# A change to a kernel

A Trainium2 kernel in raw Bass. Each change is traced through the code before it is run; then its result is given, and at the end why.

## The inputs

From the reference program:

~~~python
D_MODEL = 2048
BATCH = 1
SEQ = 512
DEPTH = 1
Q_BLOCK = 128
HEAD_WIDTH = 128
MLA_HEADS = (D_MODEL // 2) // HEAD_WIDTH
MLA_NOPE_DIM = 128
MLA_ROPE_DIM = 64
MLA_V_DIM = 128
MLA_QK_DIM = MLA_NOPE_DIM + MLA_ROPE_DIM
MLA_Q_RANK = 768
MLA_KV_RANK = 512
MLA_WIDTH = MLA_HEADS * MLA_V_DIM
FOX_HEADS = (D_MODEL // 2) // HEAD_WIDTH
FOX_HEAD_DIM = HEAD_WIDTH
FOX_WIDTH = FOX_HEADS * FOX_HEAD_DIM
D_MIX = MLA_WIDTH + FOX_WIDTH
ROPE_THETA = 10000.0
NORM_EPS = 1e-6
IN_SPLITS = (MLA_Q_RANK, MLA_KV_RANK, MLA_ROPE_DIM, MLA_WIDTH,
             FOX_WIDTH, FOX_WIDTH, FOX_WIDTH, FOX_HEADS, FOX_WIDTH)
D_IN = (MLA_Q_RANK + MLA_KV_RANK + MLA_ROPE_DIM + MLA_WIDTH
        + 4 * FOX_WIDTH + FOX_HEADS)
D_MIX_2 = D_MODEL
RMS_EPS = 1e-6
NEG_INF = -1e30
TINY = 1e-30
WIDTH_A = D_MIX_2 // 2
HEAD_DIM_A = 128
N_HEADS_A = WIDTH_A // HEAD_DIM_A
N_KV_A = 2
GROUP_A = N_HEADS_A // N_KV_A
KV_A = N_KV_A * HEAD_DIM_A
CMP_BLOCK = 32
CMP_STRIDE = 16
CMP_HIDDEN = 256
def setup_inputs(seed=0):
    out = dict(first_inputs(seed))
    for name, value in second_inputs(seed + 1).items():
        if name != "x":
            out[name + "_2"] = value
    return out
def setup_inputs(seed=0):
    import zlib
    import numpy as np
    out = dict(_drawn_inputs(seed))
    spreads = {}
    factors = {'g_q_latent': 8.0,
     'g_kv_latent': 7.053,
     'g_post': 4.019,
     'cmp_k_w1_2': 3.95,
     'cmp_k_w2_2': 3.97,
     'cmp_k_pos_2': 8.0,
     'cmp_v_pos_2': 6.965,
     'sinks_2': 27.795,
     'norm_g_2': 8.0,
     'final_g_2': 32.801}
    for name, (base, spread) in spreads.items():
        noise = np.random.default_rng([zlib.crc32(name.encode()), seed]).standard_normal(out[name].shape)
        drawn = base * np.exp(spread * noise) if base else spread * noise
        out[name] = __import__('jax').numpy.asarray(drawn.astype(out[name].dtype))
    for name, factor in factors.items():
        out[name] = (out[name] * factor).astype(out[name].dtype)
    return out
~~~

## The kernel

This version passes the check below. Parts that the changes do not touch are left out, as marked.

~~~python
import math
from contextlib import ExitStack
import concourse.bass as bass
from concourse import mybir
import numpy as np
F32 = mybir.dt.float32
F32R = mybir.dt.float32r
BF16 = mybir.dt.bfloat16
I32 = mybir.dt.int32
ALU = mybir.AluOpType
ACT = mybir.ActivationFunctionType
AX = mybir.AxisListType
S = 512
P = 128
NQ = S // P
D = 2048
KT = D // P
QR_T, KV_T = 6, 4
NHEAD = 8
NPAIR = 8
NCMP, JB = 31, 32
EPS = 1e-6
NEG = -1e30
# ... lines 24 to 29 stand in the diff
U_LAT = U_GATE + 12
# ... lines 31 to 37 stand in the diff
U_Q0 = U_GA + 2
U_W2 = U_Q0 + 2
U_A = U_W2 + 3
U_KVB = U_A + 4 * (NHEAD - 1)
U_B = U_KVB + 4
U_OUT2 = U_B + 4 * NPAIR
U_END = U_OUT2 + 32
# ... lines 45 to 48 left out
N_MLA = N_G6 + 2
N_OUT1 = N_MLA + 28
N_CMPIN = N_OUT1 + 16
# ... lines 52 to 63 left out
BANDED = 896
# ... lines 65 to 70 left out
TOKENS = (slice(0, 256), slice(256, 512))
# ... lines 72 to 75 left out
class At:
    def __init__(self, base, lap=0, per=0):
        self.base, self.lap, self.per = base, lap, per
    def __call__(self, more=0):
        return self.base + more + self.lap * self.per if self.per else self.base + more
    def on(self, more):
        return At(self.base + more, self.lap, self.per)
    def slot(self):
# ... lines 84 to 93 stand in the diff
        _build(nc, t, ctx)
def _build(nc, d, ctx):
    base = -(-nc.sbuf_base // 32) * 32
    arena = nc.sbuf_usable_end - base
    at = {"next": base}
    def place(name, shape, dtype=F32, offset=None):
        size = int(np.prod(shape[1:])) * (2 if dtype == BF16 else 4)
        if offset is None:
            offset = at["next"]
            at["next"] = offset + -(-size // 32) * 32
        at[name] = offset
        assert offset + size <= base + arena, (name, offset + size - base - arena)
        return nc.alloc_sbuf_tensor_at(name, shape, dtype, offset=offset)
    raw = [place(f"raw{s}", [P, 1024]) for s in range(SLOTS)]
    wh = [place(f"wh{s}", [P, 1024], F32R) for s in range(SLOTS)]
    wl = [place(f"wl{s}", [P, 1024], F32R) for s in range(SLOTS)]
    xh = place("xh", [P, KT, S], F32R)
    xl = place("xl", [P, KT, S], F32R)
    o = place("o", [P, KT, S])
    rb = place("rb", [P, S])
    y = place("y", [P, S])
    yv = place("yv", [P, S])
    e_t = place("e_t", [P, S])
    gate = place("gate", [P, S])
    prob = place("prob", [P, 2 * BANDED])
    pth = place("pth", [P, 2 * BANDED], F32R)
    ptl = place("ptl", [P, 2 * BANDED], F32R)
    ident = place("ident", [P, P])
    ones = place("ones", [P, P])
# ... lines 123 to 131 left out
    stage = at["next"]
    acc = place("acc", [P, S], offset=at["prob"])
# ... lines 134 to 136 left out
    def pair(name, shape, offset=None):
# ... lines 138 to 154 left out
    cum = place("cum", [NHEAD, S], offset=at["prob"] + 5120)
    lf = pair("lf", [P, NQ, NHEAD], offset=at["pth"])
    zf = place("zf", [P, 3, 32], offset=at["prob"])
    ang = [e_t, y, gate]
# ... lines 159 to 164 left out
    qr = [place("qr_a", [P, S], F32R), place("qr_b", [P, S], F32R)]
    cosq, sinq = place("cosq", [P, S]), place("sinq", [P, S])
    rkv = place("rkv", [P, S], offset=at["prob"] + 5120)
    rq = place("rq", [P, S], offset=at["gate"])
# ... lines 169 to 174 stand in the diff
    cos2 = place("cos2", [P, S])
    sin2 = place("sin2", [P, S])
    vcp = place("vcp", [96, 2, P], F32R)
    gat = place("gat", [P, NQ, 24])
    kv0 = at["next"]
    def group_kv(g, where):
        def both(name, shape, first, second):
            return place(name + "_h", shape, F32R, first), place(name + "_l", shape, F32R, second)
        end = where + 4352
        last = at["ptl"] + 5120 if g else end + 10240
        ksx = both(f"ks{g}", [P, 32 + S], where, where + 2176)
        return {"ksx": ksx, "kc": [part[:, 0:32] for part in ksx], "ks": [part[:, 32:32 + S] for part in ksx],
                "kw": both(f"kw{g}", [P, S], end, end + 2048),
                "vs": both(f"vs{g}", [P, NQ, P], end + 4096, end + 6144),
# ... lines 189 to 195 left out
    blk = place("blk", [P, JB // 2, 64], offset=kv0 + 16640)
# ... lines 197 to 205 left out
    oh = [place("oh0", [P, KT, 256], offset=kv0 + 4096), place("oh1", [P, KT, 256], offset=at["xh"])]
# ... lines 207 to 214 left out
        return cvec[:, cv[name][0] + j:cv[name][0] + j + w]
    def bank(name):
        return ctx.enter_context(nc.psum_tensor(name, [P, S], F32))
# ... lines 218 to 223 stand in the diff
    raw_full = [sem(f"raw_full{s}") for s in range(SLOTS)]
    w_hi, w_lo, w_used = sem("w_hi"), sem("w_lo"), sem("w_used")
    cvec_in, consts_in, x_in = sem("cvec_in"), sem("consts_in"), [sem(f"x_in{i}") for i in range(9)]
    pos_in, tri_in, tab2_in = sem("pos_in"), sem("tri_in"), sem("tab2_in")
    x_hi, x_lo, sq_done, sq_used = sem("x_hi"), sem("x_lo"), sem("sq_done"), sem("sq_used")
    acc_ready, sum_done, ms_done, rs_done, rb_done = (sem("acc_ready"), sem("sum_done"), sem("ms_done"),
                                                      sem("rs_done"), sem("rb_done"))
    y_done, ev_act, r_done = sem("y_done"), sem("ev_act"), sem("r_done")
    vt_done = sem("vt_done")
    s_done, nm_done, p_exp, p_norm = sem("s_done"), sem("nm_done"), sem("p_exp"), sem("p_norm")
    pn_tile, pn_head = sem("pn_tile"), sem("pn_head")
    inv_done, p_wide = sem("inv_done"), sem("p_wide")
    pt_done, pt_hi, pt_lo, pv_done, o_done = (sem("pt_done"), sem("pt_hi"), sem("pt_lo"), sem("pv_done"),
                                              sem("o_done"))
    sc_done, pc_exp, pc_norm, ptc_done, ptc_hi, ptc_lo = (sem("sc_done"), sem("pc_exp"), sem("pc_norm"),
                                                          sem("ptc_done"), sem("ptc_hi"), sem("ptc_lo"))
    red, tab, lfs, lft, cumd = sem("red"), sem("tab"), sem("lfs"), sem("lft"), sem("cumd")
    lat_act, cumh, cum_out = sem("lat_act"), sem("cumh"), sem("cum_out")
    bias_in, bias_masked = sem("bias_in"), sem("bias_masked")
    xn_in, xn_done, xn_out = sem("xn_in"), sem("xn_done"), sem("xn_out")
    xn_in2 = sem("xn_in2")
    xr1_in, xr1c_in, x_added = sem("xr1_in"), sem("xr1c_in"), [sem(f"x_added{i}") for i in range(4)]
    gad, hact, hdve, hpe, fin, stored = sem("gad"), sem("hact"), sem("hdve"), sem("hpe"), sem("fin"), sem("stored")
    blk_made, blk_hi, blk_lo, hid_turned = sem("blk_made"), sem("blk_hi"), sem("blk_lo"), sem("hid_turned")
    prescaled, fin_pool = sem("prescaled"), sem("fin_pool")
    kraw_in, kr_roped, kr_hi = sem("kraw_in"), sem("kr_roped"), sem("kr_hi")
# ... lines 250 to 255 stand in the diff
    four_done, raw_first, first_hi, first_lo = sem("four_done"), sem("raw_first"), sem("first_hi"), sem("first_lo")
    block = ctx.enter_context(nc.Block())
    @block.sync
    def _(sp):
        sp.dma_start(cvec[:, :n], d["cvec"]).then_inc(cvec_in, 16)
        def x_part(i):
            tiles = slice(X_PARTS[i], X_PARTS[i + 1])
            sp.dma_start(o[:, tiles, :], d["xt"][:, tiles, :]).then_inc(x_in[i], 16)
        def first_unit(u):
            sp.dma_start(raw[u % SLOTS][:, :], d["w"][u, :, :]).then_inc(raw_full[u % SLOTS], 16)
        sp.dma_start(raw[0][:, 0:512], d["w"][0, :, 0:512]).then_inc(raw_first, 16)
        x_part(0)
        sp.dma_start(raw[0][:, 512:1024], d["w"][0, :, 512:1024]).then_inc(raw_full[0], 16)
# ... lines 269 to 272 left out
        for i in range(5, 9):
            sp.wait_ge(w_lo, i - 4)
            x_part(i)
            first_unit(i - 1)
# ... lines 277 to 290 stand in the diff
                    sp.wait_ge(fin_pool, hf * POOL_TILES + j1)
                else:
                    sp.wait_ge(fin, hf * (KT - POOL_TILES) + j1 - POOL_TILES)
                sp.dma_start(d["out"][:, hf, j0:j1, :], oh[hf][:, j0:j1, :]).then_inc(stored, 16)
        sp.wait_ge(stored, 16 * 2 * len(STORES))
    @block.gpsimd
    def _(g):
# ... lines 298 to 302 left out
        for h in range(NHEAD):
# ... lines 304 to 309 left out
                    w = P * (t + 1)
                    g.dma_start(d["decay"][:, ROW[t]:ROW[t] + w], cum[:, 0:w]).then_inc(cum_out, 16)
                g.wait_ge(cum_out, 16 * NQ)
# ... lines 313 to 324 stand in the diff
            g.dma_start(d["xn"][:, k0:k0 + 4, :], o[:, k0:k0 + 4, :]).then_inc(xn_out, 16)
        for j in range(ADDED, KT):
            if j >= ADDED + 4:
                x_is_added(j - 4)
            g.wait_ge(scaled, j + 1 - ADDED)
            g.dma_start(o[:, j, :], d["xt"][:, j, :], accum_op=ALU.add).then_inc(x_added[j % 4], 16)
# ... lines 331 to 337 left out
        g.wait_ge(r_done, N_KVB)
        g.dma_start(cos2[:, :], d["cos_b"]).then_inc(tab2_in, 16)
        g.dma_start(sin2[:, :], d["sin_b"]).then_inc(tab2_in, 16)
        g.wait_ge(o_done, 32)
        for j in range(2):
            g.dma_start(xr2[j][:, :], d["xn"][:, j, :]).then_inc(xn_in if j == 0 else xn_in2, 16)
        with g.Fori(0, KT // 2 - 1) as i:
            for j in range(2):
                g.wait_ge(y_done, N_OUT2 + 1 + j + i * 2)
# ... lines 347 to 349 left out
        for hf in range(2):
            g.wait_ge(rb_done, 5 + hf)
            for j in range(POOL_TILES):
                g.tensor_tensor(oh[hf][:, j, :], o[:, j, TOKENS[hf]], rb[:, TOKENS[hf]], ALU.mult).then_inc(fin_pool, 1)
    def three(pe, out, ah, al, bh, bl, first, last, shared=False):
        pe.matmul(out, ah, bh, start=first, stop=False, skip_group_check=shared)
        pe.matmul(out, ah, bl, start=False, stop=False, skip_group_check=shared)
        return pe.matmul(out, al, bh, start=False, stop=last, skip_group_check=shared)
    def unit(pe, u, tiles, out, first, last, operand=(xh, xl), ready=None, free=None, used=True):
        s = u.slot()
        pe.wait_ge(w_lo, u(1))
        if free is not None:
            pe.wait_ge(y_done, free)
# ... lines 363 to 368 left out
        if used:
            ins.then_inc(w_used, 1)
    def half(pe, u, n_at, h, free, ready=None, into=None):
        unit(pe, u, [(i, 8 * h + i) for i in range(8)], (into or pj[n_at % 2])[:, :], h == 0, h == 1,
             ready=ready, free=free if h == 0 else None)
# ... lines 374 to 391 left out
    def pe_out(pe, a, vv, first=True, last=True, outs_done=None):
        if first and outs_done is not None:
            pe.wait_ge(o_done, outs_done)
# ... lines 395 to 401 left out
    def pe_turn_v(pe, strip, into=px, rests=1):
        pe.wait_ge(y_done, strip)
        pe.wait_ge(r_done, strip - rests)
# ... lines 405 to 407 left out
    def pe_together(pe, u, n_at, steps, count, order=NATURAL, strips=(0, 1)):
        for j in steps:
            pe.wait_ge(x_lo, count + j + 1)
            for s in strips:
                at_ = At(u + 2 * (j // 8) + s)
                if j % 8 == 0:
                    pe.wait_ge(w_lo, at_(1))
                if j == 0 and n_at + s >= 2:
                    pe.wait_ge(y_done, n_at + s - 1)
# ... lines 417 to 419 left out
                if j % 8 == 7:
                    ins.then_inc(w_used, 1)
    def pe_four(pe, u0, count, outs, summed, halved=False):
        for u in range(8):
            steps = [(2 * u + a, s) for a in range(2) for s in range(4)]
            slot = (u0 + u) % SLOTS
# ... lines 426 to 469 left out
    def pe_values(pe, u0, first):
        for u in range(8):
            slot = (u0 + u) % SLOTS
# ... lines 473 to 488 left out
            for i, (j, t) in enumerate(steps):
# ... lines 490 to 496 left out
                if first and j == KT - 1 and t == 0:
                    pe.wait_ge(consts_in, 16 * 5)
                    pe.wait_ge(sq_used, KT)
                    for t_ in range(NQ):
                        end = pe.matmul(px[:, t_:t_ + 1], acc[:, P * t_:P * t_ + P], ones[:, 0:1], start=t_ == 0,
# ... lines 502 to 529 left out
    def _(pe):
# ... lines 531 to 534 left out
        half(pe, At(8), 0, 0, None, into=po)
        pe_spread(pe, 0, (px,))
        half(pe, At(9), 0, 1, None, into=po)
# ... lines 538 to 562 left out
        def fox(h, last):
            u, n = lap(h), N_FOX + 3 * h + 3
            for s in range(8 if last else 6):
                if s == 0:
                    pe.wait_ge(r_done, n - 1)
# ... lines 568 to 616 left out
        def mla(p, u, n_, steps):
            a = A_MLA + 2 * p
            pe.wait_ge(r_done, n_(-3))
# ... lines 620 to 635 left out
            pe.wait_ge(r_done, n_(-1) if steps else n_(0))
# ... lines 637 to 649 left out
            else:
                pe_together(pe, U_OUT1, N_OUT1, range(11, 13), 2 * KT - 6, EARLY)
# ... lines 652 to 657 left out
        pe.wait_ge(y_done, n0(5))
        with pe.Fori(0, 3) as p:
            mla(p, At(U_MLA + 8, p, 8), At(N_MLA + 7, p, 7), True)
        mla(3, At(U_OUT1), At(N_OUT1), False)
        for steps, strips in ((range(13, 15), (0,)), (range(13, 15), (1,)), (range(15, KT), (0, 1))):
# ... lines 663 to 674 stand in the diff
        pe_four(pe, U_CMPIN, 3 * KT - 6, sb, summed=(4, 0))
        for s in range(8):
            half(pe, At(U_KV + s), N_KV + s // 2, s % 2, (N_KV - 4 if s < 4 else N_KV - 1 + s // 2))
        def turn_hidden(which):
# ... lines 679 to 682 left out
        def w1_unit(i):
# ... lines 684 to 687 left out
            pe.wait_ge(w_lo, u(1))
# ... lines 689 to 694 left out
            ins.then_inc(w_used, 1)
# ... lines 696 to 703 left out
        def gate_half(h):
            u = At(U_GA + h)
            pe.wait_ge(w_lo, u(1))
            if h == 0:
                pe.wait_ge(y_done, N_GA - 1)
# ... lines 709 to 715 left out
            ins.then_inc(w_used, 1)
# ... lines 717 to 725 left out
        pe.wait_ge(w_lo, u(1))
        pe.wait_ge(r_done, N_A)
# ... lines 728 to 732 left out
        ins.then_inc(w_used, 1)
# ... lines 734 to 739 left out
        def a_head(h, g_, u, n_):
            kv = kvg[g_]
            a = A_A + 2 * h
            pe.wait_ge(r_done, n_(-1))
# ... lines 744 to 891 left out
    def act_hi(a, u, cols=1024):
        s = u.slot()
        a.wait_ge(raw_full[s], (u.round() + 1) * 16)
        if u.per or u.base >= SLOTS:
            a.wait_ge(w_used, u(1 - SLOTS))
        a.activation(wh[s][:, :cols], raw[s][:, :cols], ACT.Copy).then_inc(w_hi, 1)
# ... lines 898 to 900 left out
    def act_part_v(a, turned, dst, src=px):
# ... lines 902 to 914 left out
        cols = slice(ROW[3], ROW[3] + S)
# ... lines 916 to 930 left out
    def _(a):
# ... lines 932 to 1010 left out
        def two_strips(u, evac, more=()):
            act_hi(a, u.on(2))
            act_hi(a, u.on(3))
            evac(0)
            act_hi(a, u.on(4))
            act_hi(a, u.on(5))
            for m in more:
                act_hi(a, u.on(m))
            evac(1)
# ... lines 1020 to 1047 left out
        a.wait_ge(w_used, U_G6 + 3)
        lat_hi(range(8))
        a.wait_ge(w_used, U_G6 + 4)
        lat_hi(range(8, QR_T + KV_T))
        act_gate(a, N_G6 + 1, y[:, :])
        def mla_evacs(n_, k_):
            if k_ in (2, 6):
                return
            if k_ == 3:
                a.wait_ge(y_done, n_(3) + 1)
                a.activation(qr[0][0:64, :], y[0:64, :], ACT.Copy)
                a.activation(qr[1][64:128, :], y[64:128, :], ACT.Copy).then_inc(ev_act, 1)
# ... lines 1060 to 1079 left out
        def out_hi(tiles):
            for j in tiles:
                a.activation(xh[:, j, :], o[:, j, :], ACT.Copy).then_inc(x_hi, 1)
        def mla(p, u, n_, steps):
# ... lines 1084 to 1086 left out
            else:
                a.wait_ge(w_used, U_OUT1)
                a.wait_ge(o_done, 12)
# ... lines 1090 to 1107 left out
            else:
                a.wait_ge(o_done, 14)
                out_hi(EARLY[8:10])
                a.wait_ge(o_done, 15)
# ... lines 1112 to 1128 left out
        with a.Fori(0, 3) as p:
            mla(p, At(U_MLA + 8, p, 8), At(N_MLA + 7, p, 7), True)
        mla(3, At(U_OUT1), At(N_OUT1), False)
        out_hi(EARLY[13:15])
        for j in range(2):
            act_hi(a, At(U_OUT1 + 4 + j))
        a.wait_ge(o_done, 16)
        out_hi(EARLY[15:])
        def out_square(n_, src):
# ... lines 1138 to 1156 stand in the diff
            if j < ADDED:
                a.wait_ge(xn_done, j + 1)
            else:
                a.wait_ge(x_added[j % 4], 16 * (j // 4 + (j % 4 >= ADDED)))
            a.activation(xh[:, j, :], o[:, j, :], ACT.Copy, scale=c("g_2", j)).then_inc(x_hi, 1)
            if j >= 2:
                a.wait_ge(sq_used, KT + j - 1)
            a.activation(sq[j % 2][:, :], o[:, j, :], ACT.Square).then_inc(sq_done, 1)
            if j in (5, 7, 9, 11):
                act_hi(a, At(U_CMPIN + (j + 3) // 2))
        act_hi(a, At(U_CMPIN + 8))
        act_rms(a, 4)
        act_hi(a, At(U_CMPIN + 9))
        def blocks_hi(i):
            a.wait_ge(blk_made, i + 1)
            a.activation(blkp[i // 2][:, 16 * (i % 2):16 * (i % 2) + 16, 0:64], blk[:, :, :], ACT.Copy).then_inc(blk_hi, 1)
# ... lines 1173 to 1191 left out
        def hidden_tanh(which):
            a.wait_ge(w_used, U_KVV + 12 * which + 12)
            a.activation(hsum[:, :], sb[which][64:128, 0:256], ACT.Copy).then_inc(low_out, 1)
# ... lines 1195 to 1213 left out
        a.activation(gat[:, :, :], px[:, :].rearrange("p (t d) -> p t d", t=NQ)[:, :, 0:24], ACT.Tanh,
                     scale=0.5).then_inc(ev_act, 1)
# ... lines 1216 to 1219 left out
        a.wait_ge(w_used, U_W2 + 1)
        a.activation(kvg[0]["kc"][0][:, :], px[:, 0:32], ACT.Copy)
        a.activation(kvg[1]["kc"][0][:, :], px[:, 32:64], ACT.Copy).then_inc(hact, 1)
        act_hi(a, At(U_W2 + 2))
        a.wait_ge(hpe, 1)
        a.activation(vcp[:, :, :], px[0:96, 0:256].rearrange("p (g d) -> p g d", g=2), ACT.Copy).then_inc(hact, 1)
        act_hi(a, At(U_A))
        act_hi(a, At(U_A + 1))
        def a_head(h, g_, u, n_, last):
# ... lines 1229 to 1240 left out
            a.activation(ptc[:, :], px[0:96, :], ACT.Copy).then_inc(ptc_hi, 1)
# ... lines 1242 to 1327 left out
    def lo(v_, u, cols=1024):
        s = u.slot()
        v_.wait_ge(w_hi, u(1))
        v_.tensor_tensor(wl[s][:, :cols], raw[s][:, :cols], wh[s][:, :cols].bitcast(F32), ALU.subtract)\
          .then_inc(w_lo, 1)
    def take(v_, n_, bank_, used, times, dst, done=w_used):
        v_.drain()
        v_.wait_ge(done, used)
        src = pj[bank_] if isinstance(bank_, int) else bank_
        v_.tensor_tensor(dst, src[:, :], times[:, :], ALU.mult).then_inc(y_done, 1)
    def take_rope(v_, bank_, used, cos_, sin_, half_, dst, rows=P, done=w_used):
        v_.drain()
        v_.wait_ge(done, used)
        src = pj[bank_] if isinstance(bank_, int) else bank_
# ... lines 1342 to 1354 left out
    def rest_v(v_, n_, pr, src=px):
# ... lines 1356 to 1362 left out
    def maxima(v_, i, scale, biased=False):
# ... lines 1364 to 1372 left out
    def divide(v_, i, times=None, tile_done=None, tiles=NQ):
        v_.drain()
        v_.wait_ge(p_exp, 4 * i + 4)
        ins = v_.reciprocal(rinv[:, 0:4], lsum[:, 0:4])
# ... lines 1377 to 1399 left out
    def o_at(reg):
        if isinstance(reg, int):
            return o[:, reg, :]
        return o[:, bass.ds(reg, 1), :].rearrange("p a n -> p (a n)")
# ... lines 1404 to 1416 left out
    def token_rms(v_, i, c0=0, c1=NQ):
# ... lines 1418 to 1433 left out
    def _(v_):
# ... lines 1435 to 1569 left out
        def two_strips(u, evac, more=()):
            lo(v_, u.on(2))
            lo(v_, u.on(3))
            evac(0, u(2))
            lo(v_, u.on(4))
            lo(v_, u.on(5))
            for m in more:
                lo(v_, u.on(m))
            evac(1, u(4))
# ... lines 1579 to 1600 left out
        for first, laps, into in ((0, 3, acc), (3, 1, sq[0])):
            with v_.Fori(first, first + laps) as i:
                def evac(j, used):
                    take(v_, None, (N_LAT + j) % 2, used, rb,
                         lat[:, bass.ds(i * 2 + j, 1), :].rearrange("p a n -> p (a n)"))
                    lat_evac(N_LAT + j + i * 2, into)
# ... lines 1607 to 1636 left out
        def mla_take(k_, used, first=False):
# ... lines 1638 to 1644 left out
        def rest_of(n_, k_):
            if k_ == 3:
                v_.drain()
                v_.wait_ge(ev_act, n_(3) + 1)
                v_.tensor_tensor(qr[0][64:128, :], y[0:64, :], qr[0][0:64, :].bitcast(F32), ALU.subtract)
                v_.tensor_tensor(qr[1][0:64, :], y[64:128, :], qr[1][64:128, :].bitcast(F32), ALU.subtract)\
                  .then_inc(r_done, 1)
# ... lines 1652 to 1682 left out
        def mla(p, u, n_, steps, first=False):
# ... lines 1684 to 1732 left out
            else:
# ... lines 1734 to 1736 left out
                v_.memset(acc[:, :], 0.0)
                for j in range(2):
                    lo(v_, At(U_OUT1 + 4 + j))
            head_out(v_, i + 1, o_at(p * 2 + 1), o_at(p * 2 + 1))
        mla(0, At(U_MLA + 8), At(N_MLA + 7), True, True)
        with v_.Fori(1, 3) as p:
            mla(p, At(U_MLA + 8, p, 8), At(N_MLA + 7, p, 7), True)
        mla(3, At(U_OUT1), At(N_OUT1), False)
        out_lo(range(15, KT))
        def add_square(n_):
# ... lines 1747 to 1774 stand in the diff
            if j >= ADDED:
                ins.then_inc(scaled, 1)
        def residual(j):
            v_.drain()
            v_.wait_ge(xr1_in if j < 2 else xr1c_in, 16)
            v_.tensor_tensor(o[:, j, :], o[:, j, :], xr1[:, j, :] if j < 2 else xr1c[:, 0, :], ALU.add)\
# ... lines 1781 to 1795 left out
        v_.tensor_tensor(acc[:, :], sq[0][:, :], sq[1][:, :], ALU.add).then_inc(sq_used, 2)
        scale_tile(5)
        scale_tile(6)
        new_rest(3)
        scale_tile(7)
        square_in(2, KT)
# ... lines 1802 to 1807 stand in the diff
            new_rest(j)
            square_in(j - 1, KT)
            if j in (6, 8, 10, 12):
                lo(v_, At(U_CMPIN + j // 2 + 1))
        square_in(KT - 1, KT)
        v_.drain().then_inc(acc_ready, 1)
        lo(v_, At(U_CMPIN + 8))
        rms_ms(v_, 4, D)
        rms_rb(v_, 4, rb)
        v_.wait_ge(tab2_in, 32)
        v_.tensor_tensor(cos2[:, :], cos2[:, :], rb[:, :], ALU.mult)
        v_.tensor_tensor(sin2[:, :], sin2[:, :], rb[:, :], ALU.mult)
        lo(v_, At(U_CMPIN + 9))
        def take_cmp(j):
            b = sb[j]
            used, done = (j + 1, four_done) if j < 3 else (U_CMPIN + 8, w_used)
# ... lines 1824 to 1827 left out
            v_.drain().then_inc(r_done, 1)
# ... lines 1829 to 1834 left out
        def blocks(i):
# ... lines 1836 to 1838 left out
            for g_ in range(2):
                src = cmp_in[i // 2][:, g_, :].rearrange("p (c j) -> p c j", j=16)
# ... lines 1841 to 1844 left out
        def blocks_lo(i):
# ... lines 1846 to 1848 left out
            v_.tensor_tensor(blkp[i // 2][:, half_, 64:128], blk[:, :, :], blkp[i // 2][:, half_, 0:64].bitcast(F32),
                             ALU.subtract).then_inc(blk_lo, 1)
# ... lines 1851 to 1859 left out
        v_.wait_ge(blk_zero, 1)
# ... lines 1861 to 1871 left out
        def hidden_lo(which):
            v_.drain()
            v_.wait_ge(hact, 2 * which + 2)
            v_.scalar_tensor_tensor(hidp[1][:, which, :, :], sb[2 + which][:, 0:P].rearrange("p (m c) -> p m c", m=2),
                                    0.5, hidp[0][:, which, :, :].bitcast(F32), ALU.mult, ALU.subtract).then_inc(hdve, 1)
        def hidden_sum(which):
            v_.wait_ge(low_out, which + 1)
            v_.tensor_tensor(hsum[:, :], hsum[:, :], sb[which][0:64, 0:256], ALU.add).then_inc(low_in, 1)
            v_.drain()
            v_.wait_ge(hact, 2 * which + 1)
            v_.scalar_tensor_tensor(hid[:, :], hide[:, :], 1.0, hsum[:, :], ALU.add, ALU.mult).then_inc(gad, 1)
        def lo_gate(h):
            s = (U_GA + h) % SLOTS
            v_.wait_ge(w_hi, U_GA + h + 1)
# ... lines 1886 to 1888 left out
            v_.tensor_copy(tiles[0][:, :, 32:56], tiles[1][:, :, 0:24].bitcast(F32)).then_inc(w_lo, 1)
# ... lines 1890 to 2083 left out
        last = NPAIR - 2
# ... lines 2085 to 2089 left out
        def out2(first, i, banks=(pj[N_OUT2 % 2], pj[1 - N_OUT2 % 2])):
            def evac(j, used):
                v_.drain()
                v_.wait_ge(xn_in if j == 0 else xn_in2, 16 * (first // 2 + 1) + i * 16)
                v_.wait_ge(w_used, used)
                v_.tensor_tensor(o_at(first + j + i * 2), banks[j][:, :], xr2[j][:, :], ALU.add)\
                  .then_inc(y_done, 1)
                add_square(N_OUT2 + 1 - 4 + first + j + i * 2)
# ... lines 2098 to 2105 left out
        def scale_out(hf):
            for j in range(POOL_TILES, KT):
                v_.scalar_tensor_tensor(oh[hf][:, j, :], o[:, j, TOKENS[hf]], c("g_fin", j),
                                        (po, sb[3])[hf][:, 0:256], ALU.mult, ALU.mult).then_inc(fin, 1)
        def last_evac(hf, j):
            v_.wait_ge(part_done, 2 * hf + j + 1)
            v_.tensor_tensor(o[:, 14 + j, TOKENS[hf]], last_bank[hf][j][:, 0:256], xr2[j][:, TOKENS[hf]], ALU.add)\
              .then_inc(y_done, 1)
        for hf in range(2):
# ... lines 2115 to 2118 left out
            v_.wait_ge(ev_act, N_OUT2 + KT - 4 - 1 + 2 * hf)
            v_.tensor_tensor(acc[:, TOKENS[hf]], acc[:, TOKENS[hf]], e_t[:, TOKENS[hf]], ALU.add)
            v_.drain().then_inc(acc_ready, 1)
# ... lines 2122 to 2130 left out
def kernel(**inputs):
# ... lines 2132 to 2137 left out
    units = []
# ... lines 2139 to 2203 left out
    both = [np.concatenate([64 * p + r(64), 64 * (p + 8) + r(64)]) for p in range(NPAIR)]
    for p in range(NPAIR):
        strip(w2, off[9] + both[p])
        strip(w2, off[12] + both[p])
# ... lines 2208 to 2215 stand in the diff
    sgn64 = np.where(part % 64 < 32, -1, 1).astype(f)
    sgn128 = np.where(part < 64, -1, 1).astype(f)
    tok = r(S).astype(f)
    ang_a = (tok[None, :] * inv128[part % 64][:, None]).astype(f)
# ... lines 2220 to 2256 left out
~~~

## The check

Each version is built for the chip and then run in the instruction-level simulator with its race detector on. The run must end, and the outputs must be finite and agree with the reference within bounds. A version can fail by a data race, a semaphore race, a deadlock, NaN or inf, wrong values, a read of memory that it has not written, or a refusal by the build. The simulator fills memory that was never written with NaN and refuses most reads of bytes that still belong to an earlier tile. The race detector takes semaphore waits and drains, with what follows from them, as order. Queue order serves between TensorE's matmuls and transposes, except in the row-tile case below; on another engine it does not order a compute instruction's write after an earlier compute instruction's read, whatever the distance. It also counts as data races, when nothing orders them, two engines on one PSUM bank and 32-partition quadrant, reads included; two matmuls from different row tiles of one tiling mode into one bank and quadrant; and two Pool instructions in which different Q7 cores both read or both write the same 16 partitions, the cores being counted from each operand's start partition. A wait on an engine's compute instruction covers its earlier compute instructions. Most reads of SBUF or PSUM bytes last written under another tensor's name are refused, padding included.

## Change 1, to the kernel above

~~~diff
--- before.py
+++ after.py
@@ -24,6 +24,8 @@
 LEAST = -3e38
 SLOTS = 4
 LEAD = 2
+PAIRS = 5
+FEWER = 4 * PAIRS
 U_MISC = 0
 U_FOX = 2
 U_GATE = U_FOX + 8 * NHEAD
@@ -31,7 +33,8 @@
 U_G6 = U_LAT + 20
 U_MLA = U_G6 + 4
 U_OUT1 = U_MLA + 32
-U_CMPIN = U_OUT1 + 32
+U_PAIRS = U_OUT1 + 12
+U_CMPIN = U_PAIRS + 8 * 5
 U_KV = U_CMPIN + 8
 U_KVV = U_KV + 8
 U_GA = U_KVV + 24
@@ -84,10 +87,14 @@
         assert self.per % SLOTS == 0
         return self.base % SLOTS
     def round(self):
-        r = self.base // SLOTS
+        r = (self.base - FEWER if self.base >= U_CMPIN else self.base) // SLOTS
         return r + self.lap * (self.per // SLOTS) if self.per else r
 def lap(h):
     return 16 + 6 * h + (8 if h > 3 else 0)
+def conv(q, i=0):
+    return U_PAIRS + 8 * q + i
+def pair_unit(q, m):
+    return U_PAIRS + 4 * q + m
 def build(nc, t):
     ctx = ExitStack()
     with ctx:
@@ -169,6 +176,16 @@
     qb = pair("qb", [P, S], offset=at["xh"] + 12 * 2048)
     kb = pair("kb", [P, S], offset=at["xh"] + 14 * 2048)
     vb = (place("vb_h", [P, NQ, P], F32R, at["pth"] + 5120), place("vb_l", [P, NQ, P], F32R, at["ptl"] + 5120))
+    chunks = [at["rb"] + 6144 * i for i in (0, 2, 3, 4)] + [stage + 6144 * i for i in range(4)]
+    th = [place(f"th{i}", [P, 3, 256], F32R, chunks[i]) for i in range(8)]
+    tl = [place(f"tl{i}", [P, 3, 256], F32R, chunks[i] + 3072) for i in range(8)]
+    tf = [place(f"tf{i}", [P, 3, 256], offset=chunks[i] + 3072) for i in range(8)]
+    wsum = place("wsum", [P, 1024], offset=stage + 24576)
+    p1 = place("p1", [P, 256], offset=at["gate"])
+    p16 = place("p16", [P, 256], offset=at["gate"] + 1024)
+    p15 = place("p15", [P, 256], offset=at["rb"] + 30720)
+    assert at["e_t"] == at["rb"] + 6144 and at["gate"] == at["rb"] + 8192 and at["prob"] == at["rb"] + 10240
+    assert at["ptl"] + 6144 == at["rb"] + 30720
     xr1 = place("xr1", [P, 2, S], offset=at["y"])
     xr1c = place("xr1c", [P, 1, S], offset=stage + 8192)
     at["next"] = stage
@@ -218,6 +235,9 @@
     sb = [bank(f"scores{i}") for i in range(4)]
     pj = [bank(f"strip{i}") for i in range(2)]
     po, px = bank("outputs"), bank("odds")
+    def pair_banks(q):
+        return (sb[0], sb[1], sb[2]) if q % 2 == 0 else (pj[N_OUT1 % 2], pj[1 - N_OUT1 % 2], po)
+    pair_from = (raw[2], wsum, raw[2], raw[3], raw[0], wsum, raw[1])
     last_bank = ((pj[N_OUT2 % 2], pj[1 - N_OUT2 % 2]), (sb[0], sb[1]))
     def sem(name):
         return ctx.enter_context(nc.semaphore(name))
@@ -250,6 +270,8 @@
     scaled, part_done = sem("scaled"), sem("part_done")
     low_out, low_in = sem("low_out"), sem("low_in")
     warm = sem("warm")
+    t_made, t_hi, t_lo, t4_hi, t4_lo = sem("t_made"), sem("t_hi"), sem("t_lo"), sem("t4_hi"), sem("t4_lo")
+    s_made, p1_out, w_part = sem("s_made"), sem("p1_out"), sem("w_part")
     blk_zero = sem("blk_zero")
     diag_done, spread = sem("diag_done"), sem("spread")
     vg_hi, vg_lo = sem("vg_hi"), sem("vg_lo")
@@ -277,14 +299,30 @@
             if i == 5:
                 for dst, name in ((ident, "ident"), (ones, "ones"), (mrow, "mrow"), (mwin, "mwin"), (maskc, "maskc")):
                     sp.dma_start(dst[:, :], d[name]).then_inc(consts_in, 16)
-        with sp.Fori(2, U_END // SLOTS) as r:
-            for s in range(SLOTS):
-                sp.wait_ge(w_lo, r * SLOTS + (s + 1 - SLOTS))
-                sp.dma_start(raw[s][:, :], d["w"][bass.ds(r * SLOTS + s, 1), :, :].rearrange("a p n -> p (a n)"))\
-                  .then_inc(raw_full[s], 16)
+        def loads(first, end, fewer):
+            with sp.Fori(first, end) as r:
+                for s in range(SLOTS):
+                    sp.wait_ge(w_lo, r * SLOTS + (s + 1 - SLOTS))
+                    sp.dma_start(raw[s][:, :],
+                                 d["w"][bass.ds(r * SLOTS + (s - fewer), 1), :, :].rearrange("a p n -> p (a n)"))\
+                      .then_inc(raw_full[s], 16)
+        def load(u, fewer):
+            sp.wait_ge(w_lo, u + 1 - SLOTS)
+            sp.dma_start(raw[u % SLOTS][:, :], d["w"][u - fewer, :, :]).then_inc(raw_full[u % SLOTS], 16)
+        loads(2, U_PAIRS // SLOTS, 0)
+        for u in range(U_PAIRS // SLOTS * SLOTS, U_PAIRS + SLOTS):
+            load(u, 0)
+        for q_ in range(1, PAIRS):
+            for m in range(4):
+                u = pair_unit(q_, m)
+                sp.wait_ge(w_lo, conv(q_ - 1, (4, 4, 5, 8)[m]))
+                sp.dma_start(raw[u % SLOTS][:, :], d["w"][u, :, :]).then_inc(raw_full[u % SLOTS], 16)
+        whole = -(-U_CMPIN // SLOTS)
+        for u in range(U_CMPIN, whole * SLOTS):
+            load(u, FEWER)
+        loads(whole, U_END // SLOTS, FEWER)
         for u in range(U_END // SLOTS * SLOTS, U_END):
-            sp.wait_ge(w_lo, u + 1 - SLOTS)
-            sp.dma_start(raw[u % SLOTS][:, :], d["w"][u, :, :]).then_inc(raw_full[u % SLOTS], 16)
+            load(u, FEWER)
         for hf in range(2):
             for j0, j1 in STORES:
                 if j0 < POOL_TILES:
@@ -313,12 +351,13 @@
             g.wait_ge(bias_in, 16 * (h + 1))
             g.dma_start(mfox[:, :], d["decay"][h:h + 1, :].to_broadcast((P, CAUSAL)), accum_op=ALU.add)\
              .then_inc(bias_masked, 16)
-        g.wait_ge(o_done, 16)
-        g.memset(blk[:, :, :], 0.0).then_inc(blk_zero, 1)
+        g.wait_ge(w_used, conv(PAIRS - 1, 5))
         g.dma_start(xr1[:, :, :], d["xt"][:, 0:2, :]).then_inc(xr1_in, 16)
         g.dma_start(xr1c[:, :, :], d["xt"][:, 2:3, :]).then_inc(xr1c_in, 16)
         g.dma_start(cos2[:, :], d["cos_a"]).then_inc(tab2_in, 16)
         g.dma_start(sin2[:, :], d["sin_a"]).then_inc(tab2_in, 16)
+        g.wait_ge(w_used, conv(PAIRS - 1, 6))
+        g.memset(blk[:, :, :], 0.0).then_inc(blk_zero, 1)
         def x_is_added(j):
             g.wait_ge(x_added[j % 4], 16 * (j // 4 + (j % 4 >= ADDED)))
         def xn_store(k0):
@@ -663,12 +702,40 @@
             pe_together(pe, U_OUT1, N_OUT1, steps, 2 * KT - 6, EARLY, strips)
         for s in range(4):
             half(pe, At(U_OUT1 + 4 + s), N_OUT1 + s // 2, s % 2, None, into=sb[s // 2])
-        with pe.Fori(1, KT // 2 - 1) as i:
-            for s in range(4):
-                half(pe, At(U_OUT1 + 4 + s, i, 4), N_OUT1 + s // 2, s % 2, N_OUT1 + 1 + s // 2 + i * 2)
+        for s in range(4):
+            half(pe, At(U_OUT1 + 8 + s), N_OUT1 + s // 2, s % 2, N_OUT1 + 1 + s // 2)
+        def product(q, i, out, first, bh, bl):
+            pe.wait_ge(w_lo, conv(q, 8 if i == 6 else i + 1))
+            slot = conv(q, i) % SLOTS
+            for k_ in range(8):
+                cols = slice(P * k_, P * k_ + P)
+                ins = three(pe, out[:, 0:256], wh[slot][:, cols], wl[slot][:, cols], bh(k_), bl(k_),
+                            first and k_ == 0, k_ == 7, True)
+            ins.then_inc(w_used, 2 if i == 6 else 1)
+        def of_x(first, tokens):
+            return lambda k_: xh[:, first + k_, tokens], lambda k_: xl[:, first + k_, tokens]
+        def of_t(j):
+            return lambda k_: th[k_][:, j, :], lambda k_: tl[k_][:, j, :]
+        for q_ in range(PAIRS):
+            bx, bz, by = pair_banks(q_)
+            pe.wait_ge(y_done, N_OUT1 + 2 * q_ + 4)
+            product(q_, 0, bx, True, *of_x(0, TOKENS[0]))
+            if q_ == 0:
+                pe.wait_ge(t_lo, 8)
+            product(q_, 1, bz, True, *of_t(0))
+            product(q_, 2, by, True, *of_t(1))
+            pe.wait_ge(p1_out, q_ + 1)
+            product(q_, 3, bx, False, *of_x(8, TOKENS[0]))
+            pe.wait_ge(w_part, 3 * q_ + 2)
+            product(q_, 4, by, False, *of_t(2))
+            product(q_, 5, bz, False, *of_x(8, TOKENS[1]))
+            pe.wait_ge(w_part, 3 * q_ + 3)
+            if q_ == 0:
+                pe.wait_ge(t4_lo, 2)
+            product(q_, 6, by, False, *of_x(0, TOKENS[1]))
         pe_token_sums(pe, 3, N_OUT1 + KT)
         for i in range(2):
-            pe.matmul(sb[3][:, :], ones[:, :], rb[:, :], start=True, stop=True)
+            pe.matmul(sb[3][:, :], ones[:, :], acc[:, :], start=True, stop=True)
         pe_spread(pe, 1, (po,))
         for i in range(WARM_MID):
             pe.matmul(px[:, :], ones[:, :], gate[:, :], start=True, stop=True)
@@ -1138,19 +1205,80 @@
             a.wait_ge(y_done, n_ + 1)
             a.activation(e_t[:, :], src, ACT.Square).then_inc(ev_act, 1)
         a.activation(nms[:, 8:9], c("invf"), ACT.Sqrt)
-        for j in range(2):
+        def square_of(j):
             out_square(N_OUT1 + j, o[:, j, :])
-        with a.Fori(0, KT // 2 - 2) as i:
-            two_strips(At(U_OUT1 + 4, i, 4), lambda j: out_square(
-                N_OUT1 + 2 + j + i * 2, o[:, bass.ds(2 * i + 2 + j, 1), :].rearrange("p a n -> p (a n)")))
-        def last_square(j):
-            if j == 0:
-                out_square(N_OUT1 + KT - 2, o[:, KT - 2, :])
+        def t_tile(k_):
+            a.wait_ge(t_made, k_ + 1)
+            a.activation(th[k_][:, :, :], tf[k_][:, :, :], ACT.Copy).then_inc(t_hi, 1)
+        def plain_hi(m):
+            act_hi(a, At(U_OUT1 + m))
+        def pair_hi(q, i):
+            if q == PAIRS:
+                act_hi(a, At(U_CMPIN + i))
                 return
-            a.wait_ge(acc_ready, 3)
-            a.wait_ge(w_used, U_CMPIN)
-            a.activation(e_t[:, :], pj[1 - N_OUT1 % 2][:, :], ACT.Square).then_inc(ev_act, 1)
-        two_strips(At(U_CMPIN - 4), last_square, more=(6,))
+            if i in (0, 3, 6):
+                u = pair_unit(q, {0: 0, 3: 1, 6: 3}[i])
+                a.wait_ge(raw_full[u % SLOTS], (u // SLOTS + 1) * 16)
+            else:
+                a.wait_ge(s_made, 4 * q + {1: 1, 4: 2, 2: 3, 5: 4}[i])
+            a.wait_ge(w_used, conv(q, i - 3))
+            a.activation(wh[conv(q, i) % SLOTS][:, :], pair_from[i][:, :], ACT.Copy).then_inc(w_hi, 2 if i == 6 else 1)
+        def last_tile(b):
+            a.wait_ge(w_used, U_PAIRS)
+            a.activation(xh[:, 4 * b:4 * b + 4, TOKENS[1]], o[:, 8 + 4 * b:12 + 4 * b, TOKENS[0]], ACT.Copy)\
+             .then_inc(t4_hi, 1)
+        plain_hi(6)
+        t_tile(0)
+        square_of(0)
+        t_tile(1)
+        plain_hi(7)
+        square_of(1)
+        t_tile(2)
+        t_tile(3)
+        plain_hi(8)
+        square_of(2)
+        plain_hi(9)
+        t_tile(4)
+        t_tile(5)
+        square_of(3)
+        plain_hi(10)
+        plain_hi(11)
+        t_tile(6)
+        t_tile(7)
+        square_of(4)
+        for i in range(3):
+            pair_hi(0, i)
+        square_of(5)
+        for q_ in range(PAIRS):
+            bx, _, _ = pair_banks(q_)
+            j = 6 + 2 * q_
+            pair_hi(q_, 3)
+            if q_ == 0:
+                last_tile(0)
+            else:
+                square_of(j - 2)
+            a.wait_ge(w_used, conv(q_, 1))
+            a.wait_ge(y_done, N_OUT1 + j)
+            a.activation(p1[:, :], bx[:, 0:256], ACT.Copy).then_inc(p1_out, 1)
+            pair_hi(q_, 4)
+            if q_ == 0:
+                last_tile(1)
+            else:
+                a.wait_ge(r_done, N_OUT1 + j - 1)
+                square_of(j - 1)
+            pair_hi(q_, 5)
+            pair_hi(q_, 6)
+            a.wait_ge(w_used, conv(q_, 4))
+            a.activation(o[:, j, TOKENS[0]], bx[:, 0:256], ACT.Copy)
+            for i in range(3 if q_ < PAIRS - 1 else 2):
+                pair_hi(q_ + 1, i)
+        a.drain()
+        square_of(KT - 2)
+        a.wait_ge(r_done, N_OUT1 + KT - 1)
+        a.activation(e_t[:, TOKENS[1]], o[:, KT - 1, TOKENS[1]], ACT.Square)
+        a.wait_ge(y_done, N_OUT1 + KT)
+        a.activation(e_t[:, TOKENS[0]], o[:, KT - 1, TOKENS[0]], ACT.Square).then_inc(ev_act, 1)
+        act_hi(a, At(U_CMPIN + 2))
         act_root(a, 3)
         act_hi(a, At(U_CMPIN + 3))
         for j in range(KT):
@@ -1747,28 +1875,142 @@
             v_.drain()
             v_.wait_ge(ev_act, n_)
             v_.tensor_tensor(acc[:, :], acc[:, :], e_t[:, :], ALU.add).then_inc(r_done, 1)
-        def out1(first, i, last=False, banks=(pj[N_OUT1 % 2], pj[1 - N_OUT1 % 2])):
-            def evac(j, used):
-                v_.drain()
-                if last and j == 1:
-                    v_.wait_ge(ev_act, N_OUT1 + KT)
-                v_.wait_ge(w_used, used)
-                v_.tensor_copy(o_at(first + j + i * 2), banks[j][:, :]).then_inc(y_done, 1)
-                if last and j == 1:
-                    v_.drain().then_inc(r_done, 1)
-                else:
-                    add_square(N_OUT1 + 1 + first + j + i * 2)
-                if last and j == 0:
-                    v_.drain().then_inc(acc_ready, 1)
-            return evac
-        for j in range(2):
-            out1(0, 0)(j, U_OUT1 + 3 + j)
-        two_strips(At(U_OUT1 + 4), out1(2, 0, banks=sb[0:2]))
-        with v_.Fori(1, KT // 2 - 2) as i:
-            two_strips(At(U_OUT1 + 4, i, 4), out1(2, i))
-        two_strips(At(U_CMPIN - 4), out1(14, 0, True), more=(6,))
+        def out1(j):
+            src = sb[j - 2] if j in (2, 3) else pj[(N_OUT1 + j) % 2]
+            v_.drain()
+            v_.wait_ge(w_used, U_OUT1 + (3 + j if j < 2 else 2 + 2 * j))
+            v_.tensor_copy(o[:, j, :], src[:, :]).then_inc(y_done, 1)
+        def out1_square(j):
+            add_square(N_OUT1 + 1 + j)
+        def t_of(k_):
+            early, late = TOKENS
+            v_.tensor_tensor(tf[k_][:, 0, :], o[:, k_, late], o[:, k_, early], ALU.subtract)
+            v_.tensor_tensor(tf[k_][:, 2, :], o[:, 8 + k_, late], o[:, k_, late], ALU.subtract)
+            v_.drain()
+            v_.tensor_tensor(tf[k_][:, 1, :], o[:, 8 + k_, late], tf[k_][:, 0, :], ALU.subtract)
+            v_.drain()
+            v_.tensor_tensor(o[:, 8 + k_, early], o[:, 8 + k_, early], tf[k_][:, 1, :], ALU.subtract).then_inc(t_made, 1)
+        def t_rest(k_):
+            v_.wait_ge(t_hi, k_ + 1)
+            v_.tensor_tensor(tl[k_][:, :, :], tf[k_][:, :, :], th[k_][:, :, :].bitcast(F32), ALU.subtract)\
+              .then_inc(t_lo, 1)
+        def last_rest(b):
+            v_.wait_ge(t4_hi, b + 1)
+            hi = xh[:, 4 * b:4 * b + 4, TOKENS[1]]
+            v_.tensor_tensor(xl[:, 4 * b:4 * b + 4, TOKENS[1]], o[:, 8 + 4 * b:12 + 4 * b, TOKENS[0]], hi.bitcast(F32),
+                             ALU.subtract).then_inc(t4_lo, 1)
+        def plain_lo(m):
+            lo(v_, At(U_OUT1 + m))
+        def pair_lo(q, i):
+            if q == PAIRS:
+                lo(v_, At(U_CMPIN + i))
+                return
+            slot = conv(q, i) % SLOTS
+            v_.wait_ge(w_hi, conv(q, 8 if i == 6 else i + 1))
+            v_.tensor_tensor(wl[slot][:, :], pair_from[i][:, :], wh[slot][:, :].bitcast(F32), ALU.subtract)\
+              .then_inc(w_lo, 2 if i == 6 else 1)
+        def loaded(q, m):
+            u = pair_unit(q, m)
+            v_.wait_ge(raw_full[u % SLOTS], (u // SLOTS + 1) * 16)
+        def first_sums(q):
+            loaded(q, 2)
+            loaded(q, 3)
+            v_.tensor_tensor(wsum[:, :], raw[0][:, :], raw[1][:, :], ALU.add).then_inc(s_made, 1)
+            loaded(q, 0)
+            v_.tensor_tensor(raw[0][:, :], raw[2][:, :], raw[0][:, :], ALU.subtract).then_inc(s_made, 1)
+        def third_sum(q):
+            v_.drain()
+            v_.tensor_tensor(raw[2][:, :], wsum[:, :], raw[2][:, :], ALU.subtract).then_inc(s_made, 1)
+        def fourth_sum(q):
+            v_.drain()
+            loaded(q, 1)
+            v_.tensor_tensor(wsum[:, :], raw[3][:, :], raw[2][:, :], ALU.subtract).then_inc(s_made, 1)
+        t_of(0)
+        t_of(1)
+        out1(0)
+        plain_lo(6)
+        t_rest(0)
+        out1_square(0)
+        out1(1)
+        plain_lo(7)
+        t_rest(1)
+        out1_square(1)
+        t_of(2)
+        t_of(3)
+        t_rest(2)
+        plain_lo(8)
+        t_rest(3)
+        out1(2)
+        out1_square(2)
+        plain_lo(9)
+        t_of(4)
+        t_of(5)
+        t_rest(4)
+        out1(3)
+        out1_square(3)
+        t_rest(5)
+        plain_lo(10)
+        t_of(6)
+        plain_lo(11)
+        t_of(7)
+        t_rest(6)
+        out1(4)
+        out1_square(4)
+        t_rest(7)
+        pair_lo(0, 0)
+        first_sums(0)
+        pair_lo(0, 1)
+        third_sum(0)
+        pair_lo(0, 2)
+        fourth_sum(0)
+        out1(5)
+        out1_square(5)
+        for q_ in range(PAIRS):
+            bx, bz, by = pair_banks(q_)
+            j = 6 + 2 * q_
+            more = q_ < PAIRS - 1
+            pair_lo(q_, 3)
+            if q_ == 0:
+                last_rest(0)
+            pair_lo(q_, 4)
+            if q_ == 0:
+                last_rest(1)
+            else:
+                out1_square(j - 2)
+            v_.wait_ge(p1_out, q_ + 1)
+            v_.wait_ge(w_used, conv(q_, 2))
+            v_.tensor_tensor(p15[:, :], bz[:, 0:256], p1[:, :], ALU.add).then_inc(w_part, 1)
+            pair_lo(q_, 5)
+            if q_ > 0:
+                out1_square(j - 1)
+            v_.wait_ge(w_used, conv(q_, 3))
+            v_.tensor_tensor(p16[:, :], by[:, 0:256], p1[:, :], ALU.add).then_inc(w_part, 1)
+            pair_lo(q_, 6)
+            if more:
+                pair_lo(q_ + 1, 0)
+            v_.drain()
+            v_.wait_ge(w_used, conv(q_, 5))
+            v_.tensor_tensor(o[:, j + 1, TOKENS[1]], by[:, 0:256], p15[:, :], ALU.add).then_inc(w_part, 1)
+            if more:
+                first_sums(q_ + 1)
+                pair_lo(q_ + 1, 1)
+                third_sum(q_ + 1)
+            else:
+                pair_lo(q_ + 1, 0)
+            v_.wait_ge(w_used, conv(q_, 6))
+            v_.tensor_tensor(o[:, j, TOKENS[1]], bz[:, 0:256], p16[:, :], ALU.add).then_inc(y_done, 1)
+            if more:
+                pair_lo(q_ + 1, 2)
+                fourth_sum(q_ + 1)
+            else:
+                pair_lo(q_ + 1, 1)
+                out1_square(j)
+                v_.drain().then_inc(acc_ready, 1)
+            v_.wait_ge(w_used, conv(q_, 8))
+            v_.tensor_tensor(o[:, j + 1, TOKENS[0]], by[:, 0:256], p1[:, :], ALU.add).then_inc(y_done, 1)
+        v_.drain().then_inc(r_done, 1)
         token_rms(v_, 3)
-        lo(v_, At(U_CMPIN + 3))
+        lo(v_, At(U_CMPIN + 2))
         v_.wait_ge(spread, 2)
         def scale_tile(j):
             ins = v_.scalar_tensor_tensor(o[:, j, :], o[:, j, :], c("g_post", j), po[:, :], ALU.mult, ALU.mult)
@@ -1802,6 +2044,7 @@
         scale_tile(8)
         new_rest(4)
         square_in(3, KT)
+        lo(v_, At(U_CMPIN + 3))
         for j in range(5, KT):
             if j + 4 < KT:
                 scale_tile(j + 4)
@@ -2208,8 +2451,9 @@
     wo2 = np.concatenate([a["w_out_2"][0][:1024]] + [a["w_out_2"][0][1024 + b] for b in both], 0)
     for j in range(KT):
         strip(wo2, P * j + r(P))
-    units[U_OUT2 + 1], units[U_OUT2 + 2] = units[U_OUT2 + 2], units[U_OUT2 + 1]
-    assert len(units) == U_END
+    first = U_OUT2 - FEWER
+    units[first + 1], units[first + 2] = units[first + 2], units[first + 1]
+    assert len(units) == U_END - FEWER
     inv64 = (np.float32(10000.0) ** (-r(0, 64, 2).astype(f) / np.float32(64))).astype(f)
     inv128 = (np.float32(10000.0) ** (-r(0, 128, 2).astype(f) / np.float32(128))).astype(f)
     part = r(P)
~~~

### Trace

1. Hunks, in order.
- Constants: PAIRS=5, FEWER=20, U_PAIRS=U_OUT1+12, U_CMPIN=U_PAIRS+40; `round()` subtracts FEWER from U_CMPIN on.
- `conv` numbers conversions, 8 per pair; `pair_unit` numbers loaded units, 4 per pair.
- New SBUF names: th/tl/tf (eight 6144-byte chunks over rb..ptl and stage), wsum at stage+24576, p1/p16 over gate, p15 at rb+30720.
- `pair_banks`, `pair_from`, and semaphores t_made, t_hi, t_lo, t4_hi, t4_lo, s_made, p1_out, w_part.
- SP: loads split into plain, pair and shifted parts.
- Pool: waits on w_used instead of o_done; blk's memset moves later.
- PE: strips 6..15 become seven products per pair of strips; a warm matmul reads acc instead of rb.
- ACT and Vector: new evacuation, sums and splitting.
- Host: unit indices shift by FEWER.

2. Numbering. U_LAT=78, U_G6=98, U_MLA=102, U_OUT1=134, U_PAIRS=146, U_CMPIN=186. Pair units run 146..165, and 186-20=166, so the data index is continuous. 146%4=2, so m=0..3 land in raw[2], raw[3], raw[0], raw[1]. conv i=0..6 uses wh slots 2,3,0,1,2,3,0. U_CMPIN gets slot 2 and round 166//4=41, the 42nd load of slot 2. Consistent.

3. Is the algebra right? A11=raw[2], A12=raw[3], A21=raw[0], A22=raw[1]. `wsum` = A21+A22 = S1; raw[0] = A11-A21 = S3; raw[2] = S1-A11 = S2; wsum = A12-S2 = S4. `t_of` makes T1 = B12-B11, T3 = B22-B12, T2 = B22-T1, and B21-T2 = -T4 in o[8+k, early]. The products give bx = P1 then P1+P2; bz = P5 then P5+P3; by = P6, then +P7, then -P4. The outputs are C11 = bx, C22 = by+p15, C12 = bz+p16 and C21 = by+p1, each taken at the right product count. These are Winograd's formulas.

4. Are raw slots refilled too early? SP waits for w_lo at conv(q-1, 4, 4, 5, 8). raw[2] is last read by `fourth_sum`, ahead of `pair_lo(q,3)`, which raises w_lo to conv(q,4). raw[3] ends there too, raw[0] at conv 5 and raw[1] at conv 8. Units 186..189 wait for 183, 184, 185, 186 against needs of 182, 182, 183, 186. The refills are ordered.

5. Are wh/wl reused safely? `a.wait_ge(w_used, conv(q, i - 3))`: for i=4, slot 2 was product 0's, finished at conv(q,1). For i=2, conv(q-1,7) is passed only when product 6 adds 2, giving conv(q-1,8). Vector's wl write follows w_hi, so the order carries over.

6. PSUM banks. q=0 uses sb0..2 after y_done N_OUT1+4, which covers strips 2 and 3. q=1 uses the pj banks and po after N_OUT1+6. Within a pair, product 3 waits for p1_out before touching bx; product 4 waits for w_part 3q+2, covering both p15's read of bz and p16's read of by; product 6 waits for 3q+3. ACT's late read of bx precedes its own conversions for the pair after, so q+2's product 0, behind w_lo, follows it. Starts are True once per bank, and the Trainium skill's PSUM page has later matmuls without first_mm accumulate where bits are set. No conflict.

7. Lifetimes of T data. `t_of(k)` precedes every overwrite of o[k]; o[8..15, early] is copied by `last_tile` at q=0, before q=1 writes o[8]. tl overwrites tf in place, but `t_rest` waits for t_hi, which follows t_made on the last reader of tf. Pool's xr1/cos2 loads follow product 4 (`conv(PAIRS - 1, 5)`), and blk's memset follows product 5, wsum's last use. p1's rewrite waits for y_done N_OUT1+j, after both reads of the previous pair. Sound.

8. Vector's own write-after-read hazards. The skill's VectorE page says that a next op not held starts before the earlier one has drained, and the check states that queue order on this engine does not order a write after an earlier read. So each overwritten operand needs a drain or a semaphore round trip.
- `third_sum`: raw[2] is read by the S3 subtraction and then overwritten; `v_.drain()` stands between.
- `fourth_sum`: wsum is read and then overwritten; a drain stands between.
- p15, p16: the drain before the C22 add and those in the sums cover them.
- `first_sums`: `tensor_tensor(wsum, raw[0], raw[1], ADD).then_inc(s_made, 1)`, then `loaded(q, 0)`, then `tensor_tensor(raw[0], raw[2], raw[0], SUB)`. The first instruction reads all 1024 columns of raw[0]; the second writes the same bytes. No drain separates them.

9. Can `loaded(q, 0)` supply the order? It waits for raw_full[2], raised by SP's DMA of pair_unit(q,0). For q=0 that is unit 146, issued after w_lo 143; for q=1 it is issued after w_lo conv(0,4). Both precede the ADD on Vector and neither depends on it. The ADD's s_made is waited on only by ACT (`pair_hi` i=1), and nothing returns from ACT to Vector before the subtraction; `pair_lo(q,1)` with its w_hi wait comes afterwards. The subtraction's in-place read of raw[0] is its own and harmless; the ADD's read is what stays open. q=0..4 all repeat this, so it is met at the first pair on every schedule.

10. A second concern lies later. The WARM_MID matmul still reads `gate[:, :]`, whose bytes were last written as p1 and p16. Whether token_rms or the spread rewrites gate under its own name is in left-out lines, so this stays open; it would be a refused read, met after all five pairs.

11. Capacity: the new names overlay existing space, and the chunk asserts match (e_t +6144, gate +8192, prob +10240; p15 ends at ptl's end, 31744). acc keeps rb+10240..12288, clear of the chunks. Operand types are F32/F32R on SBUF, with one PSUM input per Vector add, which is legal.

12. Weighing: numbering, algebra, banks and refills hold. The unordered overwrite of raw[0] in `first_sums` is certain under the stated detector and comes before the possible stale read of gate. The forecast is a data race on raw[0] between two Vector instructions.

Verdict before the run: it fails with a data race (chance of passing: 8 in 100).

### Result

The version passed the check.

## Why change 1 passed

A near version read memory that it had not written, or went out of bounds:

~~~text
RuntimeError: Attempt to read data for sbuf tensor rb_64 (id: 21) accessed memory that's potentially conflicting with
  - th0_132 (line 113, 
~~~

From that version to this one:

~~~diff
--- before.py
+++ after.py
@@ -736,5 +736,5 @@
         pe_token_sums(pe, 3, N_OUT1 + KT)
         for i in range(2):
-            pe.matmul(sb[3][:, :], ones[:, :], rb[:, :], start=True, stop=True)
+            pe.matmul(sb[3][:, :], ones[:, :], acc[:, :], start=True, stop=True)
         pe_spread(pe, 1, (po,))
         for i in range(WARM_MID):
~~~

The riskiest spot is the warm matmul after the sixteen strips. `chunks[0]` is `at["rb"]`, so `th0` (3 x 256 x 4 = 3072 bytes) covers all 2048 bytes of `rb` and the start of `y`. In the near version this matmul still read `rb[:, :]`, and the message names `rb_64` against `th0_132`. The deciding rule is the check's: most reads of SBUF or PSUM bytes last written under another tensor's name are refused, and this matmul's read of `rb[:, :]` was.

This version reads `acc[:, :]`. `acc` lies at `at["prob"]`, which the assert puts at rb+10240, so it spans 10240 to 12288. The asserts place `gate` (holding `p1`, `p16`) at 8192 to 10240; the next chunk starts at rb+12288 and `p15` at rb+30720. No new name covers `acc`, which the square sums keep writing under its own name. Vector's later writes to `acc` follow `v_.wait_ge(spread, 2)`; `pe_spread(pe, 1, (po,))` stands after the warm matmuls on PE, and a wait on an engine's compute instruction covers its earlier compute instructions.

The pair in `first_sums` was not reported. No printed drain or semaphore orders its two instructions. Likely the detector does not count it because the subtraction itself reads `raw[0]` before writing it; no run isolates this.

The trace in hindsight. Steps 8 and 9 went wrong. They took the addition reading `raw[0]`, followed by `v_.tensor_tensor(raw[0][:, :], raw[2][:, :], raw[0][:, :], ALU.subtract)`, as a certain race. That `loaded(q, 0)` gives no order is correct. "Met at the first pair on every schedule" was assumed: the step called the in-place read harmless without asking whether it changes how the overwrite is judged. The stated rule, read literally, supports the forecast, and the printed code does not settle this pair; the pass does.

Step 1 noted the move from `rb` to `acc` and the chunks over `rb`, and step 11 placed `acc` clear of the chunks, but neither said that the overlay makes that edit necessary. The `chunks` line and the matmul show it.

Step 10's second concern, the `gate` read in the warm-up loop, did not fail in the passing version. Whether a line rewrites `gate` before that loop, and the value of `WARM_MID`, are not printed. Step 7 speaks of both reads of `p1`; there are three, for `p15`, `p16` and the last add into `o[:, j + 1, TOKENS[0]]`, and the `y_done` wait covers all three because the last one raises it. A pass in the simulator settles neither point for the chip.

To carry over. When new tiles are laid over old buffers, list every remaining read of the old names, warm-up matmuls included, and check who last wrote those bytes. Do not call a same-engine overwrite after an earlier read certain when the overwriting instruction itself reads exactly the same bytes, as with `raw[0]` here.
